# A change to a kernel

A Trainium2 kernel in raw Bass. Each change is traced through the code before it is run; then its result is given, and at the end why.

## The inputs

From the reference program:

~~~python
D_MODEL = 1024
BATCH = 1
SEQ = 256
DEPTH = 1
DEC_BATCH = 8
DEC_SEQ = 1
PAST_LEN = 2048
PAGE_SIZE = 128
EPS = 1e-6
GDN_HEADS = 8
GDN_DK = 128
GDN_DV = 128
CONV_W = 4
GDN_CHUNK = 64
MLA_HEADS = 8
Q_LORA = 512
KV_LORA = 512
NOPE_DIM = 128
ROPE_DIM = 64
V_DIM = 128
ROPE_THETA = 10000.0
Q_BLOCK = 128
MLA_SCALE = (NOPE_DIM + ROPE_DIM) ** -0.5
D_FF = 4 * D_MODEL
QKV_WIDTH = GDN_HEADS * (2 * GDN_DK + GDN_DV)
Z_WIDTH = GDN_HEADS * GDN_DV
LATENT_WIDTH = KV_LORA + ROPE_DIM
GATE_WIDTH = 2 * D_MODEL
OFF_Z = QKV_WIDTH
OFF_BETA = OFF_Z + Z_WIDTH
OFF_DECAY = OFF_BETA + GDN_HEADS
OFF_QDOWN = OFF_DECAY + GDN_HEADS
OFF_KVDOWN = OFF_QDOWN + Q_LORA
OFF_GATES = OFF_KVDOWN + LATENT_WIDTH
IN_WIDTH = OFF_GATES + GATE_WIDTH
IN_SPLITS = (OFF_Z, OFF_BETA, OFF_DECAY, OFF_QDOWN, OFF_KVDOWN, OFF_GATES)
kernel_name = 'hybrid_gdn_mla_gated_decoder_step'
~~~

The reference program's inputs, by name, type and shape:

~~~text
x_prompt: float32 [1, 256, 1024]
x_sample: float32 [8, 1, 1024]
cache_mla: float32 [1, 160, 128, 576]
state_gdn: float32 [1, 8, 8, 128, 128]
state_conv: float32 [1, 8, 3, 3072]
page_table: int32 [8, 16]
norm_mix: float32 [1, 1024]
w_in: float32 [1, 1024, 7248]
conv_w: float32 [1, 4, 3072]
a_log: float32 [1, 8]
dt_bias: float32 [1, 8]
gdn_norm: float32 [1, 128]
q_a_norm: float32 [1, 512]
w_uq: float32 [1, 512, 1536]
kv_a_norm: float32 [1, 512]
w_uk: float32 [1, 512, 1024]
w_uv: float32 [1, 512, 1024]
q_norm_nope: float32 [1, 128]
q_norm_rope: float32 [1, 64]
k_norm_nope: float32 [1, 128]
k_norm_rope: float32 [1, 64]
w_ya: float32 [1, 1024, 1024]
w_yb: float32 [1, 1024, 1024]
w_o: float32 [1, 1024, 1024]
norm_mlp: float32 [1, 1024]
w_up: float32 [1, 1024, 4096]
w_down: float32 [1, 4096, 1024]
~~~

## The kernel

This version passes the check below. Parts that the changes do not touch are left out, as marked.

~~~python
from contextlib import ExitStack
import numpy as np
import concourse.bass as bass
from concourse import mybir
F32 = mybir.dt.float32
F32R = mybir.dt.float32r
I32 = mybir.dt.int32
ALU = mybir.AluOpType
ACT = mybir.ActivationFunctionType
AX = mybir.AxisListType.X
RMAX = bass.bass_isa.ReduceOp.max
P = 128
D = 1024
TP = 256
NS = 8
T = TP + NS
KC = D // P
H = 8
EPS = 1e-6
SCALE = (128 + 64) ** -0.5
LAT = 512
ROPE = 64
# ... lines 23 to 25 left out
PAGES = PAST // PAGE
NT = NS * PAGES
NG = NT // 4
# ... lines 29 to 35 left out
FF = 4 * D
CH = 128
LEVELS = 7
_at = 0
def _col(n):
# ... lines 41 to 43 left out
    return slice(a, _at)
C_ID, C_BD, C_ROT, C_ONE = _col(P), _col(P), _col(P), _col(P)
# ... lines 46 to 86 left out
PR_CONV, PR_MIX, PR_QA, PR_KVA, PR_MLP, PR_GDN, PR_QN, PR_KN, PR_QR, PR_KR, PR_ALL = 0, 96, 104, 108, 112, 120, 121, 122, 123, 124, 125
# ... lines 88 to 97 left out
FRONT_A = ["ns", "rots", "qrow0", "qrow1", "rope0", "rope1", "qcol0", "qcol1", "rope2", "rope3", "rot0", "rot1", "rot2", "rot3", "snew"]
FRONT_A += [f"nope{h % 2 * H + h // 2}" for h in range(2 * H)]
for _j in range(H + 3):
    FRONT_A += ([f"sc{_j}"] if _j < H else []) + ([f"pv{_j - 3}"] if _j >= 3 else [])
FRONT_B = [f"row{k}" for k in range(6)] + [f"pt{h}" for h in range(H)]
# ... lines 103 to 108 stand in the diff
    return SIDE_B.index(name) + 1
def c_count(name):
    return SIDE_C.index(name) + 1
def pair_slot(i):
    k = i - B_START
    return divmod(k, B_SLOTS) if 0 <= k < HP * B_SLOTS else (None, None)
def side(name):
    return SIDE.index(name) + 1
def build(nc, I, O):
    C_in, ctx = I["consts"], ExitStack()
    with ctx:
        sems = {}
        def S(name):
            if name not in sems:
                sems[name] = ctx.enter_context(nc.semaphore(name))
            return sems[name]
# ... lines 125 to 137 left out
        xT, o = place("xT", [P, KC, T], F32, o)
# ... lines 139 to 146 left out
        rsq, o = place("rsq", [P, 3, T], F32, o)
        qeff, e = place("qeff", [P, NS, 5, 16], F32, taken["rsq"][0])
        idr, e = place("idr", [64, 64], F32R, e)
        assert e <= taken["rsq"][1]
# ... lines 151 to 153 left out
        ukh, o = place("ukh", [P, 4, D], F32R, o)
        ukl, o = place("ukl", [P, 4, D], F32R, o)
# ... lines 156 to 166 left out
        vtok, _ = place("vtok", [P, 2, D], F32, QH)
# ... lines 168 to 174 left out
        xtok, _ = place("xtok", [P, 3, D], F32, taken["ukh"][0])
        prow, _ = place("prow", [P, P], F32, taken["ukl"][0])
        assert o <= 212800, o
        ukf = [place("ukf0", [P, D], F32, taken["yb"][0])[0], place("ukf1", [P, D], F32, taken["yb"][0] + 4096)[0],
               place("ukf2", [P, D], F32, taken["qd"][0])[0], place("ukf3", [P, D], F32, ATT + 10 * LAT * 4)[0]]
# ... lines 180 to 295 left out
        zg, e = place("zg", [P, 24, T], F32, taken["ukh"][0])
# ... lines 297 to 311 left out
        ytok, o = place("ytok", [P, 3, D], F32, o)
# ... lines 313 to 315 left out
        ps = ctx.enter_context(nc.psum_tensor("ps", [P, 8, 512], F32))
# ... lines 317 to 335 left out
        NM = NP + NZ
        QP = KC + 32
        QM = QP + 24
# ... lines 339 to 367 left out
        def _(sp):
# ... lines 369 to 377 left out
            for n, parts in enumerate(front):
# ... lines 379 to 381 left out
                for at, src in parts:
                    dst = wraw[:, n % 4, at]
                    if isinstance(at, int):
                        dst = dst.rearrange("p (h e) -> p h e", h=src.shape[1])
                    sp.dma_start(dst, src).then_inc(S(f"w_landed{n % 4}"), 16)
# ... lines 387 to 395 left out
            def page(u, n):
                pg = sp.value_load(ptab[0:1, bass.ds(n, 1)] if not isinstance(n, int) else ptab[0:1, n:n + 1], min_val=0, max_val=I["cache_mla"].shape[1] - 1)
                rows_ = I["cache_mla"][0][bass.ds(pg, 1), :, :].rearrange("o p n -> p (o n)")
                sp.dma_start(clat[:, u, :], rows_[:, 0:LAT]).then_inc(S(f"pages_landed{u // 4}"), 16)
                sp.dma_start(crope[:, u, :], rows_[:, LAT:LW]).then_inc(S(f"pages_landed{u // 4}"), 16)
# ... lines 401 to 418 left out
            def pair_loads(b, k):
# ... lines 420 to 426 left out
                if k == 12:
                    sp.wait_ge(S("b_read"), b_count(f"rwB_{b}"))
                    sp.dma_start(pair_columns(O["conv_prompt"][0, 0], b), crow[0:3].rearrange("r (t c) n -> r t (c n)", t=3)).then_inc(S("conv_out"), 16)
                    sp.dma_start(pair_columns(O["conv_sample"][0, :, CONVW - 2, :], b), crow[3:11].rearrange("r (t c) n -> r t (c n)", t=3)).then_inc(S("conv_out"), 16)
                if k == 40:
                    sp.wait_ge(S("a_read"), a_count(f"s1_{b}"))
                    sp.dma_start(O["gdn_prompt"][0, 0, 2 * b:2 * b + 2].rearrange("h k v -> k h v"), st[:]).then_inc(S("gdn_out"), 16)
                if k == 43:
                    sp.wait_ge(S("a_read"), a_count(f"out3_{b}"))
                    for s_ in range(NS):
                        sp.dma_start(O["gdn_sample"][0, s_, 2 * b:2 * b + 2].rearrange("h k v -> k h v"), sst[:, s_]).then_inc(S("gdn_out"), 16)
# ... lines 438 to 447 left out
            def front_loads(i):
# ... lines 449 to 452 left out
                if i == F_NOPE + 6:
                    sp.wait_ge(S("b_read"), b_count("row5"))
                    for t in range(2):
                        sp.dma_start(O["rows_prompt"][0, 0, P * t:P * t + P, :], ltok[t][:]).then_inc(S("rows_out"), 16)
                    sp.dma_start(O["rows_sample"][0, :, 0, :], ltok[2][0:NS, :]).then_inc(S("rows_out"), 16)
# ... lines 458 to 463 left out
            sp.dma_start(O["conv_sample"][0, :, 0:CONVW - 2, :], I["state_conv"][0, :, 1:CONVW - 1, :]).then_inc(S("conv_shift"), 16)
            for i in range(2 * NT):
                n = (i - 3) // 2 + RING - 8
                if i % 8 == 3 and i >= 16 and n < NT:
# ... lines 468 to 477 left out
                if i == 2 * NT - 3:
                    z_load(2)
                    z_load(3)
            sp.wait_ge(S("half_done"), 2 * NT)
# ... lines 482 to 499 left out
            load_body(NM, 1, wyb, 0)
            load_body(NM, 2, wo, 0)
            with sp.Fori(0, 4) as i:
                load_body(NM, 3 + i, wup, 1024 * i)
# ... lines 504 to 513 stand in the diff
            sp.wait_ge(S("rows_out"), 48)
            sp.wait_ge(S("ab_landed"), 32)
        @block.gpsimd
        def _(g):
            nc.gpsimd.memset(wmisc[:], 0.0).then_inc(S("wmisc_clear"), 1)
# ... lines 519 to 524 left out
            def group(gg, y):
# ... lines 526 to 528 left out
                nc.gpsimd.tensor_tensor(gate[:], mhalf[0:1, 0, 0:1], mhalf[0:1, 0, 0:1], ALU.add)
# ... lines 530 to 533 left out
        def _(act):
# ... lines 535 to 547 left out
            def hi(n):
# ... lines 549 to 552 left out
                nc.scalar.activation(hi_of(n), wraw[:, n % 4], ACT.Copy).then_inc(S("w_hi"), 1)
            def square(out, src, sem):
                nc.scalar.activation(out, src, ACT.Square).then_inc(S(sem), 1)
            def sqrt(rows_, w):
                act.wait_ge(S("side_read"), w)
                nc.scalar.activation(rsq[0:rows_, 1], rsq[0:rows_, 0], ACT.Sqrt).then_inc(S("sqrt_done"), 1)
            act.wait_ge(S("acc_read"), KC)
            square(sq[:, 0:8, :], xT[:], "sq_ready")
# ... lines 561 to 564 left out
            act.wait_ge(S("acc_read"), KC + 4)
# ... lines 566 to 574 left out
            act.wait_ge(S("acc_read"), KC + 8)
# ... lines 576 to 579 left out
            act.wait_ge(S("acc_read"), KC + 16)
# ... lines 581 to 584 left out
            act.wait_ge(S("acc_read"), KC + 24)
# ... lines 586 to 588 left out
            act.wait_ge(S("acc_read"), KC + 28)
# ... lines 590 to 594 left out
            for h in range(0, H, 2):
                act.wait_ge(S("ukT_done"), h + 1)
                nc.scalar.activation(ukT[h], ps[:, 4 + h % 4, :], ACT.Copy).then_inc(S("ukT_act"), 1)
            def turned_page(n):
# ... lines 599 to 601 left out
                nc.scalar.activation(cTr[:, :, tokens(n)], trp, ACT.Copy).then_inc(S("ct_raw"), 1)
                act.wait_ge(S("ct_raw"), n + 1)
                wait(act, "half_done", 2 * (n - 1))
                nc.scalar.activation(cTh[:, n % 2], cTr[:, :, tokens(n)], ACT.Copy).then_inc(S("ct_hi"), 1)
            def squares(n, half_):
                k = 2 * n + half_
                act.wait_ge(S("half_done"), k + 1)
                if half_ == 0 and n % 4 == 0:
                    wait(act, "rk_ready", n // 4 - 1)
                wait(act, "ksq_ready", k - 1)
                for h in range(4):
                    i = nc.scalar.activation(ksq[:, half_, P * h:P * h + P], ps[:, k % 3, P * h:P * h + P], ACT.Square, accum_out=kss[:, n // 4 % 2, n % 4, 4 * half_ + h:4 * half_ + h + 1])
                i.then_inc(S("ksq_ready"), 1)
            def turned_rope(gg):
                act.wait_ge(S("rope_done"), gg + 1)
                wait(act, "qk_done", gg)
                nc.scalar.activation(rpT[:], ps[:, B_SUM, 0:2 * P], ACT.Copy).then_inc(S("rope_ready"), 1)
            def score_rows(gg):
                act.wait_ge(S("qk_done"), gg + 1)
                wait(act, "st_done", gg)
                nc.scalar.activation(prows[:], ps[:, B_SCORE, :], ACT.Copy).then_inc(S("ssb_ready"), 1)
# ... lines 623 to 630 left out
            def pair_high(jj):
# ... lines 632 to 634 left out
                nc.scalar.activation(bwh[:], braw[:, jj % 2], ACT.Copy).then_inc(S("bw_hi"), 1)
            def decay_steps(i):
# ... lines 637 to 646 left out
                if i == 2:
                    act.wait_ge(S("rw_clear"), 1)
                    nc.scalar.activation(rw[0:8, :], decay_raw[0:8, :], ACT.Sigmoid).then_inc(S("beta_ready"), 1)
# ... lines 650 to 654 left out
            def front_act(i):
                if F_NOPE <= i < F_NOPE + 6:
                    k = i - F_NOPE
                    rows_, c0, n_ = P if k < 4 else NS, LAT * (k % 2), LAT if k % 2 == 0 else ROPE
                    nc.scalar.activation(ltok[k // 2][0:rows_, c0:c0 + n_], rows_out(f"row{k}")[0:rows_, 0:n_], ACT.Copy).then_inc(S("b_read"), 1)
# ... lines 660 to 666 left out
                if 1 <= h < H + 1:
# ... lines 668 to 670 left out
                    nc.scalar.activation(pr[:, g_ % 3, 128:384], pr[:, g_ % 3, 128:384], ACT.Copy, scale=ls[:, g_, 1:2]).then_inc(S("p_ready"), 1)
                if 2 <= h < H + 2:
# ... lines 673 to 675 left out
                    nc.scalar.activation(pT[:, g_ % 2, :], rows_out(f"pt{g_}")[:, 0:384], ACT.Copy).then_inc(S("b_read"), 1)
            def pair_act(b, k):
                if k < 12 and k % 2 == 0 and 6 * b + k // 2 + 1 < 6 * HP:
                    pair_high(6 * b + k // 2 + 1)
                if k == 1:
                    nc.scalar.activation(csT[:].rearrange("p c n -> p (c n)"), rows_out(f"cs_{b}")[:, 0:144], ACT.Copy).then_inc(S("b_read"), 1)
                if k == 7:
                    nc.scalar.activation(crow[:, 0:4].rearrange("r c n -> r (c n)"), rows_out(f"rwA_{b}")[0:11, 0:512], ACT.Copy).then_inc(S("b_read"), 1)
                if k == 11:
                    nc.scalar.activation(crow[:, 4:6].rearrange("r c n -> r (c n)"), rows_out(f"rwB_{b}")[0:11, 0:256], ACT.Copy).then_inc(S("b_read"), 1)
# ... lines 686 to 703 left out
                if k == 16:
                    bank = rows_out(f"vt_{b}")
                    for w in range(4):
                        i = nc.scalar.activation(vt[:, w, :], bank[:, CH * w:CH * w + CH], ACT.Copy, scale=bg[:, w % 2, 2 * b + w // 2:2 * b + w // 2 + 1])
                    i.then_inc(S("b_read"), 1)
                if k == 20:
                    act.wait_ge(S("decay_exp"), 3 * b + 2)
                    bank = rows_out(f"kt_{b}")
                    for w in range(4):
                        i = nc.scalar.activation(kd[:, w, :], bank[:, CH * w:CH * w + CH], ACT.Copy, scale=colb[:, 1, w % 2, w // 2:w // 2 + 1])
                    i.then_inc(S("b_read"), 1)
                if 24 <= k < 34 and k % 2 == 0:
                    nc.scalar.activation(U_[:].rearrange("p u n -> p (u n)"), rows_out(f"ut{(k - 22) // 2}_{b}"), ACT.Copy).then_inc(S("b_read"), 1)
                if k == 25:
                    bank = rows_out(f"krow_{b}")
                    nc.scalar.activation(kst[:], bank[0:96, 0:P], ACT.Copy)
                    nc.scalar.activation(kraw[32:64], bank[32:64, 0:P], ACT.Copy).then_inc(S("b_read"), 1)
                if k == 27:
                    bank = rows_out(f"urow_{b}")
                    nc.scalar.activation(ust[:], bank[0:96, 0:P], ACT.Copy)
                    nc.scalar.activation(kraw[64:96], bank[64:96, 0:P], ACT.Copy).then_inc(S("b_read"), 1)
# ... lines 725 to 731 left out
            def z_high(i):
# ... lines 733 to 736 left out
                nc.scalar.activation(wh2[:, ns % 2], wraw2[:, i % 2], ACT.Copy).then_inc(S("w_hi"), 1)
            def beside(i):
# ... lines 739 to 741 left out
                elif i < B_START:
                    decay_steps(i - F_END)
                elif b is not None:
                    pair_act(b, k)
                elif i == 2 * NT - 8:
                    z_high(0)
                elif i == 2 * NT - 6:
                    z_high(1)
            turned_page(0)
            for n in range(NT):
                g, t = n // 4, n % 4
                if n + 1 < NT:
# ... lines 754 to 772 left out
            act.wait_ge(S("acc_read"), QP + 8)
            nc.scalar.activation(zg[:, 0:8, :], zg[:, 0:8, :], ACT.Silu).then_inc(S("z_ready"), 1)
            z_high(6)
            z_high(7)
            act.wait_ge(S("yb_part"), 1)
            nc.scalar.activation(prows[:, 0:256], ps[:, 6, 0:256], ACT.Copy).then_inc(S("yb_rows"), 1)
            z_high(8)
            z_high(9)
            act.wait_ge(S("ya_full"), 1)
# ... lines 782 to 787 stand in the diff
                nc.scalar.activation(wh2[:, ns % 2], wraw2[:, (ns - NM) % 4], ACT.Copy).then_inc(S("w_hi"), 1)
            for u in range(2):
# ... lines 790 to 805 stand in the diff
                for j in range(4):
                    act.wait_ge(S("chunk_done"), 4 * (NM + 12 + 2 * g + 1) + j + 1 + 16 * i)
                    if j == 0:
# ... lines 809 to 820 stand in the diff
            links = [0]
            def link(ins):
                links[0] += 1
                ins.then_inc(S("dve_link"), 1)
                v.wait_ge(S("dve_link"), links[0])
# ... lines 826 to 828 left out
            def acc(n, j, q, dst, norm=None):
                v.wait_ge(S("chunk_done"), 4 * n + j + 1)
                if norm is None:
                    V.tensor_copy(dst, ps[:, q % 4, 0:dst.shape[-1]]).then_inc(S("acc_read"), 1)
                else:
                    V.tensor_tensor(dst, ps[:, q % 4, 0:dst.shape[-1]], norm, ALU.mult).then_inc(S("acc_read"), 1)
            def rsqrt(name, rows_, dst, inv, k, scale=1.0, sem=None):
                b = 4 + (side(name) - 1) % 4
                v.wait_ge(S("side_done"), side(name))
                r = rsq[0:rows_]
                V.tensor_scalar(r[:, 0], ps[0:rows_, b, 0:T], inv, EPS, ALU.mult, ALU.add).then_inc(S("side_read"), 1)
# ... lines 840 to 843 left out
                link(V.tensor_scalar(r[:, 2], r[:, 2], -0.5, 1.5, ALU.mult, ALU.add))
                ins = V.scalar_tensor_tensor(dst, r[:, 1], scale, r[:, 2], ALU.mult, ALU.mult)
# ... lines 846 to 852 left out
            for c in range(KC):
                v.wait_ge(S("xT_done"), c + 1)
                V.tensor_copy(xT[:, c, :], ps[:, c % 4, 0:T]).then_inc(S("acc_read"), 1)
# ... lines 856 to 858 left out
            v.wait_ge(S("acc_read"), KC)
            link(V.tensor_tensor(xn[:], xT[:], par[:, PR_MIX:PR_MIX + KC].unsqueeze(2).to_broadcast([P, KC, T]), ALU.mult))
            split(xn[:], Ah[:], Al[:], "a_ready")
            lo(0)
            rsqrt("x_sum", P, rx[:], 1.0 / D, 1)
# ... lines 864 to 868 left out
            rsqrt("kv_sum", P, rsq[:, 1], 1.0 / LAT, 2)
            for c in range(4):
                i = V.scalar_tensor_tensor(kv[:, c, :], kv[:, c, :], par[:, PR_KVA + c:PR_KVA + c + 1], rsq[:, 1], ALU.mult, ALU.mult)
# ... lines 872 to 883 left out
            rsqrt("kr_sum", P, rsq[:, 1], 1.0 / ROPE, 3)
            V.scalar_tensor_tensor(krT[:], krT[:], par[:, PR_KR:PR_KR + 1], rsq[:, 1], ALU.mult, ALU.mult).then_inc(S("kr_scaled"), 1)
# ... lines 886 to 888 left out
            rsqrt("qd_sum", P, rsq[:, 1], 1.0 / 512, 4)
            for c in range(4):
                i = V.scalar_tensor_tensor(qd[:, c, :], qd[:, c, :], par[:, PR_QA + c:PR_QA + c + 1], rsq[:, 1], ALU.mult, ALU.mult)
# ... lines 892 to 898 left out
            V.tensor_tensor(rsq[:, 0], ps[:, 4 + (side("kr_rot") - 1) % 4, 0:T], consts[:, C_SIN], ALU.mult).then_inc(S("side_read"), 1)
            link(V.tensor_tensor(krT[:], krT[:], consts[:, C_COS], ALU.mult))
            v.wait_ge(S("side_read"), side("kr_rot"))
            V.tensor_tensor(krT[:], krT[:], rsq[:, 0], ALU.add).then_inc(S("kr_ready"), 1)
# ... lines 903 to 931 left out
            def score_parts(gg):
                v.wait_ge(S("st_done"), gg + 1)
                V.tensor_reduce(sparts[:, gg % 2].rearrange("p t a h -> p t (a h)"), stp.rearrange("p t (c n) -> p t n c", c=4)[:, :, 0:16, :], AX, ALU.add).then_inc(S("s_parts"), 1)
            def scaled(gg):
# ... lines 936 to 940 left out
                V.tensor_tensor(ssc[:, y], sparts[:, y, :, 1, :], ssc[:, y], ALU.add).then_inc(S("s_ready"), 1)
# ... lines 942 to 955 left out
            def probabilities(gg):
                v.wait_ge(S("pst_ready"), gg + 1)
                V.tensor_reduce(lall[:, gg:gg + 1, :].rearrange("p o h -> p (o h)"), pst[:, gg % 2, :, 0:8].rearrange("p t h -> p h t"), AX, ALU.add).then_inc(S("lall_done"), 1)
            def accumulate(gg):
                if gg % 4:
# ... lines 961 to 963 left out
                    V.scalar_tensor_tensor(lacc[:], lacc[:], asel[:, 0:1], ps[:, B_SUM, :], ALU.mult, ALU.add).then_inc(S("acc_done"), 1)
# ... lines 965 to 969 left out
            def latent_sum(s_):
                v.wait_ge(S("pvt_done"), s_ + 1)
                V.tensor_reduce(accT[:, s_:s_ + 1, :, :].rearrange("p o c h -> p (o c) h"), pvt.rearrange("p c (t n) -> p c n t", t=4)[:, :, 0:8, :], AX, ALU.add).then_inc(S("accT_ready"), 1)
# ... lines 973 to 986 left out
            def front_dve(i):
# ... lines 988 to 994 left out
                if i == 1:
# ... lines 996 to 999 left out
                    V.tensor_tensor(sample_heads(qr), sample_heads(qr), tmp, ALU.add).then_inc(S("qrs_ready"), 1)
# ... lines 1001 to 1017 left out
                if 6 <= i < 10:
# ... lines 1019 to 1022 left out
                    V.tensor_tensor(qr[:, p, 0:TP], qr[:, p, 0:TP], rtmp[:, p % 2, 0:TP], ALU.add).then_inc(S("qr_ready"), 1)
# ... lines 1024 to 1035 left out
                if F_NOPE <= i < F_NOPE + H:
                    for x, g, n_ in ((qn, PR_QN, 0), (kn, PR_KN, H)):
                        t = x[:, i - F_NOPE, 0:TP]
                        V.scalar_tensor_tensor(t, t, par[:, g:g + 1], a_bank(f"nope{n_ + i - F_NOPE}")[:, 0:TP], ALU.mult, ALU.mult).then_inc(S("a_read"), 1)
                h = i - F_ATT
                if 0 <= h < H:
# ... lines 1042 to 1044 left out
                    V.tensor_tensor(sc[:, h % 2, :], p_[:, 0:384], consts[:, C_NEG], ALU.add).then_inc(S("a_read"), 1)
# ... lines 1046 to 1089 left out
            def sample_conv(b):
                def tap(k):
                    rows_ = par[:, PR_CONV + 24 * k:PR_CONV + 24 * k + 24].rearrange("p (t c) -> p t c", t=3)
# ... lines 1093 to 1103 left out
            def newton(rows_, count, scale, sem):
# ... lines 1105 to 1111 left out
                split(x, lrh[0:rows_], lrl[0:rows_], sem)
# ... lines 1113 to 1121 left out
            def pair_dve(b, k):
# ... lines 1123 to 1143 left out
                if k == 13:
                    gs = bg[:, :, 32 + 2 * b:34 + 2 * b]
                    V.tensor_copy(colb[:, 0], gs)
                    V.tensor_tensor(colb[:, 1], eg[:, :, 0:TP].rearrange("p h (n i) -> p n h i", n=2)[:, :, :, CH - 1], gs, ALU.subtract).then_inc(S("decay_ready"), 1)
                if k == 14:
                    V.tensor_scalar(lr[0:4, 0], bank("l2r")[0:4, 0:T], 1.0, EPS, ALU.mult, ALU.add).then_inc(S("a_read"), 1)
# ... lines 1150 to 1220 left out
                if k == 24:
                    v.wait_ge(S("sample_ready"), 4 * b + 3)
                    link(V.tensor_tensor(small(6), small(6), small(5), ALU.mult))
                    V.tensor_tensor(oT[:, 2 * b:2 * b + 2, TP:T].rearrange("p h s -> p s h"), small(6), small(4), ALU.add).then_inc(S("sample_ready"), 1)
# ... lines 1225 to 1246 left out
                if k == 35:
                    V.tensor_copy(oT[:, heads, 0:CH], two("o0")).then_inc(S("a_read"), 1)
# ... lines 1249 to 1260 left out
                if k == 38:
                    V.tensor_copy(oT[:, heads, CH:TP], two("o1")).then_inc(S("a_read"), 1)
# ... lines 1263 to 1265 left out
                    V.tensor_tensor(st[:], st[:], two("s1"), ALU.add).then_inc(S("a_read"), 1)
# ... lines 1267 to 1270 left out
                if k == 42:
                    V.tensor_scalar(lr[0:2, 0], bank("osr")[0:2, 0:T], 1.0 / P, EPS, ALU.mult, ALU.add).then_inc(S("a_read"), 1)
# ... lines 1273 to 1283 left out
            def z_out(g):
                for j in range(4):
                    v.wait_ge(S("chunk_done"), 4 * (NP + 2 * g + 1) + j + 1)
                    V.tensor_tensor(zg[:, 4 * g + j, :], ps[:, j, 0:T], rx[:], ALU.mult).then_inc(S("acc_read"), 1)
            def beside(i):
# ... lines 1289 to 1291 left out
                elif i < B_START:
                    decay_steps(i - F_END)
                elif b is not None:
                    pair_dve(b, k)
                elif i == 2 * NT - 7:
                    z_low(0)
                elif i == 2 * NT - 5:
                    z_low(1)
            split_lo(0)
            for n in range(NT):
                g, t = n // 4, n % 4
                beside(2 * n)
                if n + 1 < NT:
# ... lines 1305 to 1314 left out
                if n == NT - 1:
# ... lines 1316 to 1319 left out
                if t == 3:
                    v.wait_ge(S("ksq_ready"), 2 * n + 2)
                    V.tensor_scalar(kss[:, g % 2], kss[:, g % 2], 1.0 / 128, EPS, ALU.mult, ALU.add).then_inc(S("ms_ready"), 1)
            def lo_at(ns, r):
                v.wait_ge(S("w_hi"), ns + 1 + 4 * r)
                V.tensor_tensor(wl2[:, ns % 2], wraw2[:, (ns - NM) % 4], wh2[:, ns % 2].bitcast(F32), ALU.subtract).then_inc(S("w_lo"), 1)
# ... lines 1326 to 1343 left out
            V.tensor_reduce(lfin[:, 0], lall[:].rearrange("p (s g) h -> p s h g", g=4), AX, ALU.add).then_inc(S("lpart_ready"), 1)
# ... lines 1345 to 1355 left out
            link(V.tensor_tensor(olat[:], olat[:], onew[:], ALU.add))
            v.wait_ge(S("lsum_done"), 1)
            link(V.tensor_tensor(lfin[:, 1].rearrange("p s h -> p (s h)"), ps[:, 5, 0:64], mfin[:, 2].rearrange("p s h -> p (s h)"), ALU.add))
# ... lines 1359 to 1362 left out
            V.tensor_tensor(oT[:], oT[:], zg[:, 0:8, :], ALU.mult).then_inc(S("ya_full"), 1)
# ... lines 1364 to 1374 left out
            lo_at(NM, 0)
            z_out(5)
            lo_at(NM + 1, 0)
            v.wait_ge(S("yb_hi"), 1)
            V.tensor_tensor(Al[:], yb[:], Ah[:].bitcast(F32), ALU.subtract).then_inc(S("yb_split"), 1)
            def row_newton(dst, k, sem):
                v.wait_ge(S("sqrt_done"), k)
                link(V.reciprocal(rsq[:, 1], rsq[:, 1]))
                link(V.tensor_tensor(rsq[:, 2], rsq[:, 1], rsq[:, 1], ALU.mult))
# ... lines 1384 to 1390 stand in the diff
                    out(4 * g + j, ps[:, j, 0:T])
            def gated_a(c, b_):
                V.tensor_tensor(mT[:, c, :], b_, zg[:, 8 + c, :], ALU.mult).then_inc(S("acc_read"), 1)
            def gated_b(c, b_):
                V.tensor_tensor(mtmp[:, c % 4, :], b_, zg[:, 16 + c, :], ALU.mult).then_inc(S("acc_read"), 1)
                v.wait_ge(S("acc_read"), QM + 8 + c + 1)
                V.tensor_tensor(mT[:, c, :], mT[:, c, :], mtmp[:, c % 4, :], ALU.add).then_inc(S("m_part"), 1)
            def residual(c, b_):
                V.tensor_tensor(xT[:, c, :], xT[:, c, :], b_, ALU.add).then_inc(S("acc_read"), 1)
            def split_m(g):
                v.wait_ge(S("m_part"), 4 * g + 4)
                cs = slice(4 * g, 4 * g + 4)
                split(mT[:, cs, :], Bh[:, cs, :], Bl[:, cs, :], "m_ready")
            def split_x2(g):
                v.wait_ge(S("acc_read"), QM + 16 + 4 * g + 4)
                cs = slice(4 * g, 4 * g + 4)
# ... lines 1407 to 1418 stand in the diff
            lo_at(NM, 2)
            merged(1, 1, gated_b)
            split_m(1)
            lo_at(NM + 1, 2)
            lo_at(NM + 2, 2)
            merged(2, 0, residual)
            lo_at(NM + 3, 2)
            split_x2(0)
            lo_at(NM, 3)
# ... lines 1428 to 1437 stand in the diff
                gg = 2 * i + g
                v.wait_ge(S("h_split"), gg + 2)
                v.wait_ge(S("acc_read"), QM + 24 + 4 * g + 4 + 8 * i)
                V.tensor_tensor(hsq[:], rel[:, g], rx[:].unsqueeze(1).to_broadcast([P, 4, T]), ALU.mult).then_inc(S("h_scaled"), 1)
                lo_at(ns, r)
                v.wait_ge(S("h_scaled"), gg + 1)
                V.tensor_tensor(hsq[:], hsq[:], hsq[:], ALU.mult).then_inc(S("hsq_ready"), 1)
                v.wait_ge(S("hsq_ready"), gg + 1)
                hs = bass.ds(4 * gg, 4)
                V.tensor_copy(Hh[:, hs, :], hsq[:]).then_inc(S("h_hi"), 1)
# ... lines 1448 to 1470 stand in the diff
            ident = consts[:, C_ID]
            ones = consts[:, C_ONE]
            def begin(name):
                k = side(name) - 1
# ... lines 1475 to 1477 left out
            def bank(q):
                if q >= 4:
                    pe.wait_ge(S("acc_read"), q - 3)
# ... lines 1481 to 1496 left out
            for c in range(KC):
                b = bank(c)
                for t in range(2):
                    nc.tensor.transpose(b[:, 128 * t:128 * t + 128], xtok[:, t, 128 * c:128 * c + 128], ident)
                nc.tensor.transpose(b[:, TP:T], xtok[0:NS, 2, 128 * c:128 * c + 128], ident[0:NS, 0:NS]).then_inc(S("xT_done"), 1)
            pe.wait_ge(S("params_landed"), 16 * 12)
            nc.tensor.transpose(begin("params")[:, 0:PR_ALL], prow[0:PR_ALL, :], ident[0:PR_ALL, 0:PR_ALL]).then_inc(S("side_done"), 1)
# ... lines 1504 to 1549 left out
            for n in (9, 10):
                pe.wait_ge(S("w_lo"), n + 1)
                for t in range(2):
                    out = bank(KC + 28 + 2 * (n - 9) + t)
                    tok = slice(128 * t, 128 * t + 128)
# ... lines 1555 to 1569 left out
            for h in range(H):
                if h >= 4:
                    pe.wait_ge(S("ukT_act" if h % 2 == 0 else "ukT_dve"), (h - 4) // 2 + 1)
                for c in range(4):
                    i = nc.tensor.transpose(ps[:, 4 + h % 4, 128 * c:128 * c + 128], ukf[c][:, 128 * h:128 * h + 128], ident)
                i.then_inc(S("ukT_done"), 1)
            pe.wait_ge(S("acc_read"), KC + 32)
            def transposes(n):
                pe.wait_ge(S(f"pages_landed{n // 4 % 3}"), 128 * (n // RING) + 128)
                wait(pe, "ct_raw", n)
                for c in range(4):
                    k = nc.tensor.transpose(trp[:, c, :], clat[:, n % RING, P * c:P * c + P], ident)
                k.then_inc(S("tr_done"), 1)
            def keys(n, half_):
                k, cols = 2 * n + half_, slice(512 * half_, 512 * half_ + 512)
                out = ps[:, k % 3, :]
                pe.wait_ge(S("ct_lo"), n + 1)
                wait(pe, "ksq_ready", k - 2)
# ... lines 1588 to 1600 left out
            def query_products(gg):
                s = gg // 4
                pe.wait_ge(S("ct_raw"), 4 * gg + 4)
# ... lines 1604 to 1635 left out
            def begin_b(name):
                wait(pe, "b_read", SIDE_B.index(name))
# ... lines 1638 to 1790 left out
            def front_pe(i):
# ... lines 1792 to 1821 left out
                if i == 4:
                    pe.wait_ge(S("a_read"), a_count("qrow1"))
                    for g in range(2):
                        p_ = begin_a(f"qcol{g}")
                        for c in range(4):
                            j = nc.tensor.transpose(p_[:, P * c:P * c + P], qrow[:, g, P * c:P * c + P], ident)
# ... lines 1828 to 1837 left out
                if F_NOPE <= i < F_NOPE + H:
                    pe.wait_ge(S("nope_split"), 1)
                    for n_ in (0, H):
                        h = n_ + i - F_NOPE
                        spread_row(f"nope{h}", 16, h, nrowh[:], nrowl[:], TP)
                if F_NOPE <= i < F_NOPE + 6:
                    k = i - F_NOPE
                    p_ = begin_b(f"row{k}")
                    t0, n_ = CH * (k // 2), CH if k < 4 else NS
                    if k % 2 == 0:
                        for c in range(4):
                            j = nc.tensor.transpose(p_[0:n_, 128 * c:128 * c + 128], kv[:, c, t0:t0 + n_], ident)
                    else:
                        j = nc.tensor.transpose(p_[0:n_, 0:ROPE], krT[0:ROPE, t0:t0 + n_], ident[0:ROPE, 0:ROPE])
                    b_done(j)
                h = i - F_ATT
                if 0 <= h < H:
# ... lines 1855 to 1857 left out
                    r = slice(64 * (h % 2), 64 * (h % 2) + 64)
# ... lines 1859 to 1862 left out
                if 2 <= h < H + 2:
                    pe.wait_ge(S("p_ready"), h - 1)
                    p_ = begin_b(f"pt{h - 2}")
                    for j in range(3):
                        k = nc.tensor.transpose(p_[:, 128 * j:128 * j + 128], pr[:, (h - 2) % 3, 128 * j:128 * j + 128], ident)
                    b_done(k)
                if h >= 3:
                    g_ = h - 3
                    pe.wait_ge(S("b_read"), b_count(f"pt{g_}"))
                    p_, hd = begin_a(f"pv{g_}"), slice(128 * g_, 128 * g_ + 128)
# ... lines 1873 to 1875 left out
            def beside(i):
# ... lines 1877 to 1879 left out
                if i == B_START - 1:
# ... lines 1881 to 1883 left out
                    for n in range(2):
                        j = nc.tensor.transpose(p_[:, 64 * n:64 * n + 64], rw[:, CH * n:CH * n + CH], ident[0:64, 0:64])
# ... lines 1886 to 1889 left out
            for n in range(NT):
# ... lines 1891 to 1893 left out
                if n + 1 < NT:
# ... lines 1895 to 1904 left out
                    latent_columns(g // 4 - 1)
                if n == NT - 1:
                    score_columns(g)
                beside(2 * n + 1)
                keys(n, 1)
# ... lines 1910 to 1919 stand in the diff
                    for kc in range(4):
                        w_hi, w_lo = wh2[:, ns % 2, kc, 128 * j:128 * j + 128], zl[:, i % 2, kc, 128 * j:128 * j + 128]
                        mm(out, w_hi, mh[:, kc, :], start=i % 2 == 0 and kc == 0, stop=False)
                        mm(out, w_hi, ml[:, kc, :], start=False, stop=False)
# ... lines 1924 to 1939 left out
            def sample_value_columns():
                pe.wait_ge(S("yb_rows"), 1)
                for g in range(2):
                    k = nc.tensor.transpose(ps[:, 7, P * g:P * g + P], prows[:, P * g:P * g + P], ident)
                k.then_inc(S("yb_sample"), 1)
            for i in range(NZ):
                ks = slice(4 * (i % 2), 4 * (i % 2) + 4)
# ... lines 1947 to 1959 left out
            def unit_at(ns, r, mh, ml, first, last, drained=None, bank0=0):
                pe.wait_ge(S("w_lo"), ns + 1 + 4 * r)
                for j in range(4):
                    if first and drained is not None:
                        pe.wait_ge(S("acc_read"), drained + j)
# ... lines 1965 to 1971 left out
            def body(ns, r, q0, mh, ml, beside=None):
                for u in range(4):
                    ks = slice(4 * (u % 2), 4 * (u % 2) + 4)
                    unit_at(ns + u, r, mh[:, ks], ml[:, ks], u % 2 == 0, u % 2 == 1, q0 + 2 * u - 3)
                    if beside:
                        beside(u)
            pe.wait_ge(S("ya_ready"), 1)
            body(NM, 0, QM, Bh, Bl)
            pe.wait_ge(S("yb_split"), 1)
# ... lines 1981 to 1997 stand in the diff
                    pe.wait_ge(S("h_split"), 2)
            pe.wait_ge(S("h_split"), 1)
# ... lines 2000 to 2018 stand in the diff
OUTPUTS = [("y_prompt", (1, TP, D)), ("y_sample", (NS, 1, D)), ("rows_prompt", (1, 1, TP, LW)), ("gdn_prompt", (1, 1, H, P, P)),
           ("conv_prompt", (1, 1, CONVW - 1, 3 * D)), ("rows_sample", (1, NS, 1, LW)), ("gdn_sample", (1, NS, H, P, P)),
           ("conv_sample", (1, NS, CONVW - 1, 3 * D))]
def kernel(**inputs):
# ... lines 2023 to 2027 left out
    I = {n: nc.dram_tensor(n, a.shape, mybir.dt.from_np(a.dtype), kind="ExternalInput").ap() for n, a in arrays.items()}
    O = {n: nc.dram_tensor(n, shape, F32, kind="ExternalOutput").ap() for n, shape in OUTPUTS}
    build(nc, I, O)
    r = run_bass_kernel_spmd(nc, [arrays], core_ids=[0])
    return tuple(r.results[0][n] for n, _ in OUTPUTS)
~~~

## The check

Each version is built for the chip and then run in the instruction-level simulator with its race detector on. The run must end, and the outputs must be finite and agree with the reference within bounds. A version can fail by a data race, a semaphore race, a deadlock, NaN or inf, wrong values, a read of memory that it has not written, or a refusal by the build. The simulator fills memory that was never written with NaN and refuses most reads of bytes that still belong to an earlier tile. The race detector takes semaphore waits and drains, with what follows from them, as order. Queue order serves between TensorE's matmuls and transposes, except in the row-tile case below; on another engine it does not order a compute instruction's write after an earlier compute instruction's read, whatever the distance. It also counts as data races, when nothing orders them, two engines on one PSUM bank and 32-partition quadrant, reads included; two matmuls from different row tiles of one tiling mode into one bank and quadrant; and two Pool instructions in which different Q7 cores both read or both write the same 16 partitions, the cores being counted from each operand's start partition. A wait on an engine's compute instruction covers its earlier compute instructions. Most reads of SBUF or PSUM bytes last written under another tensor's name are refused, padding included.

## Change 1, to the kernel above

~~~diff
--- before.py
+++ after.py
@@ -103,6 +103,8 @@
 SIDE_A = FRONT_A + ["bg"] + [f"{n}_{b}" for b in range(HP) for n in PAIR_A]
 SIDE_B = FRONT_B + [f"{n}_{b}" for b in range(HP) for n in PAIR_B]
 SIDE_C = ["x2_sum"] + [f"y{k}" for k in range(6)]
+def y_bank(k):
+    return k if k < 3 else (3, 0, 1)[k - 3]
 def a_count(name):
     return SIDE_A.index(name) + 1
 def b_count(name):
@@ -504,10 +506,20 @@
             for g in range(2):
                 for u in range(8):
                     load(NM + u % 4, 7 + 2 * g + u // 4, wdn[:, 4 * u:4 * u + 4, 512 * g:512 * g + 512])
-            sp.wait_ge(S("c_read"), len(SIDE_C))
-            sp.dma_start(O["y_prompt"][0].rearrange("(t p) n -> p t n", p=P), ytok[:, 0:2, :]).then_inc(S("y_out"), 16)
-            sp.dma_start(O["y_sample"].rearrange("b s n -> (b s) n"), ytok[0:NS, 2, :]).then_inc(S("y_out"), 16)
-            sp.wait_ge(S("y_out"), 32)
+            def y_out(t, half_):
+                cols = slice(512 * half_, 512 * half_ + 512)
+                dst = O["y_prompt"][0, P * t:P * t + P, cols] if t < 2 else O["y_sample"].rearrange("b s n -> (b s) n")[:, cols]
+                sp.dma_start(dst, ytok[0:P if t < 2 else NS, t, cols]).then_inc(S("y_out"), 16)
+            sp.wait_ge(S("c_read"), 1 + 3)
+            for t in range(3):
+                y_out(t, 0)
+            sp.wait_ge(S("c_read"), 1 + 4)
+            y_out(0, 1)
+            sp.wait_ge(S("y_act"), 1)
+            y_out(1, 1)
+            sp.wait_ge(S("c_read"), 1 + 5)
+            y_out(2, 1)
+            sp.wait_ge(S("y_out"), 16 * 6)
             sp.wait_ge(S("conv_shift"), 16)
             sp.wait_ge(S("conv_out"), 32 * HP)
             sp.wait_ge(S("gdn_out"), 16 * 9 * HP)
@@ -782,6 +794,8 @@
             nc.scalar.activation(Bh[:], oT[:], ACT.Copy).then_inc(S("ya_hi"), 1)
             z_high(10)
             z_high(11)
+            act.wait_ge(S("acc_read"), QP + 16)
+            nc.scalar.activation(zg[:, 8:16, :], zg[:, 8:16, :], ACT.Sigmoid).then_inc(S("gates_ready"), 1)
             def hi_at(ns, r):
                 act.wait_ge(S(f"w_landed{(ns - NM) % 4}"), landed_later(ns, r))
                 act.wait_ge(S("chunk_done"), 4 * (ns - 1) + 16 * r)
@@ -790,16 +804,20 @@
                 hi_at(NM + u, 0)
             act.wait_ge(S("yb_ready"), 1)
             nc.scalar.activation(Ah[:], yb[:], ACT.Copy).then_inc(S("yb_hi"), 1)
+            hi_at(NM + 2, 0)
             act.wait_ge(S("acc_read"), QP + 24)
-            nc.scalar.activation(zg[:, 8:24, :], zg[:, 8:24, :], ACT.Sigmoid).then_inc(S("gates_ready"), 1)
+            nc.scalar.activation(zg[:, 16:24, :], zg[:, 16:24, :], ACT.Sigmoid).then_inc(S("gates_ready"), 1)
+            hi_at(NM + 3, 0)
+            for u in range(2):
+                hi_at(NM + u, 1)
             def body_hi(r):
                 for u in range(4):
                     hi_at(NM + (u + 2) % 4, r + (u + 2) // 4)
-            body_hi(0)
             body_hi(1)
             body_hi(2)
             act.wait_ge(S("acc_read"), QM + 24)
             nc.scalar.activation(xsq[:], xT[:], ACT.Square).then_inc(S("xsq_ready"), 1)
+            hi_at(NM + 2, 3)
             act.wait_ge(S("c_read"), c_count("x2_sum"))
             nc.scalar.activation(rsq[:, 1], rsq[:, 0], ACT.Sqrt).then_inc(S("sqrt_done"), 1)
             def relu_group(g, i):
@@ -809,12 +827,16 @@
                         act.wait_ge(S("h_split"), 2 * i + g + 1)
                     nc.scalar.activation(rel[:, g, j, :], ps[:, j, 0:T], ACT.Relu).then_inc(S("acc_read"), 1)
             with act.Fori(0, 4) as i:
-                for g in range(2):
-                    hi_at(NM + 2 * g + (2 if g == 0 else -2), (3 if g == 0 else 4) + i)
-                    relu_group(g, i)
-                    hi_at(NM + 2 * g + (3 if g == 0 else -1), (3 if g == 0 else 4) + i)
-            for n in range(2, 16):
+                relu_group(0, i)
+                hi_at(NM + 3, 3 + i)
+                hi_at(NM, 4 + i)
+                relu_group(1, i)
+                hi_at(NM + 1, 4 + i)
+                hi_at(NM + 2, 4 + i)
+            for n in range(3, 16):
                 hi_at(NM + n % 4, 7 + n // 4)
+            act.wait_ge(S("c_done"), c_count("y4"))
+            nc.scalar.activation(ytok[:, 1, 512:1024], ps[:, y_bank(4)], ACT.Copy).then_inc(S("y_act"), 1)
         @block.vector
         def _(v):
             V = nc.vector
@@ -1384,7 +1406,6 @@
                 link(V.tensor_tensor(rsq[:, 2], rsq[:, 2], rsq[:, 0], ALU.mult))
                 link(V.tensor_scalar(rsq[:, 2], rsq[:, 2], -0.5, 1.5, ALU.mult, ALU.add))
                 V.tensor_tensor(dst, rsq[:, 1], rsq[:, 2], ALU.mult).then_inc(S(sem), 1)
-            v.wait_ge(S("gates_ready"), 1)
             def merged(r, g, out):
                 for j in range(4):
                     v.wait_ge(S("chunk_done"), 4 * (NM + 4 * r + 2 * g + 1) + j + 1)
@@ -1407,12 +1428,14 @@
                 link(V.tensor_tensor(x2n[:, cs, :], xT[:, cs, :], par[:, PR_MLP + 4 * g:PR_MLP + 4 * g + 4].unsqueeze(2).to_broadcast([P, 4, T]), ALU.mult))
                 split(x2n[:, cs, :], Ah[:, cs, :], Al[:, cs, :], "h_split")
             lo_at(NM + 2, 0)
+            v.wait_ge(S("gates_ready"), 1)
             merged(0, 0, gated_a)
             lo_at(NM + 3, 0)
             lo_at(NM, 1)
             merged(0, 1, gated_a)
             lo_at(NM + 1, 1)
             lo_at(NM + 2, 1)
+            v.wait_ge(S("gates_ready"), 2)
             merged(1, 0, gated_b)
             lo_at(NM + 3, 1)
             split_m(0)
@@ -1428,10 +1451,13 @@
             merged(2, 1, residual)
             split_x2(1)
             lo_at(NM + 1, 3)
-            def c_bank(name):
-                v.wait_ge(S("c_done"), c_count(name))
-                return ps[:, 4 + SIDE_C.index(name) % 4]
-            V.tensor_scalar(rsq[:, 0], c_bank("x2_sum")[:, 0:T], 1.0 / D, EPS, ALU.mult, ALU.add).then_inc(S("c_read"), 1)
+            def y_half(k):
+                t, rows_ = k % 3, P if k % 3 < 2 else NS
+                v.wait_ge(S("c_done"), c_count(f"y{k}"))
+                V.tensor_copy(ytok[0:rows_, t, 512 * (k // 3):512 * (k // 3) + 512], ps[0:rows_, y_bank(k)]).then_inc(S("c_read"), 1)
+            v.wait_ge(S("c_done"), c_count("x2_sum"))
+            V.tensor_scalar(rsq[:, 0], ps[:, 4, 0:T][:, 0:T], 1.0 / D, EPS, ALU.mult, ALU.add).then_inc(S("c_read"), 1)
+            lo_at(NM + 2, 3)
             row_newton(rx[:], 7, "x2_rstd")
             v.wait_ge(S("x2_rstd"), 1)
             def hidden(g, i, ns, r):
@@ -1448,23 +1474,22 @@
                 v.wait_ge(S("h_hi"), gg + 1)
                 V.tensor_tensor(Hl[:, hs, :], hsq[:], Hh[:, hs, :].bitcast(F32), ALU.subtract).then_inc(S("h_split"), 1)
             with v.Fori(0, 4) as i:
-                lo_at(NM + 2, 3 + i)
                 hidden(0, i, NM + 3, 3 + i)
                 lo_at(NM, 4 + i)
                 hidden(1, i, NM + 1, 4 + i)
+                lo_at(NM + 2, 4 + i)
             for g in range(2):
                 for u in range(8):
-                    n = 8 * g + u + 2
+                    n = 8 * g + u + 3
                     if n < 16:
                         lo_at(NM + n % 4, 7 + n // 4)
+                    if g == 1 and 1 <= u < 4:
+                        y_half(u - 1)
                 for j in range(4):
                     v.wait_ge(S("chunk_done"), 4 * (NM + 28 + 8 * g + 7) + j + 1)
                     V.tensor_tensor(xT[:, 4 * g + j, :], xT[:, 4 * g + j, :], ps[:, 4 * g + j, 0:T], ALU.add).then_inc(S("acc_read"), 1)
-            for k in range(6):
-                b_ = c_bank(f"y{k}")
-                t = k // 2
-                rows_ = P if t < 2 else NS
-                V.tensor_copy(ytok[0:rows_, t, 512 * (k % 2):512 * (k % 2) + 512], b_[0:rows_]).then_inc(S("c_read"), 1)
+            y_half(3)
+            y_half(5)
         @block.tensor
         def _(pe):
             mm = nc.tensor.matmul
@@ -1910,10 +1935,11 @@
             def z_unit(i, mh, ml):
                 ns = NP + i
                 pe.wait_ge(S("w_lo"), ns + 1)
-                if i == 0:
-                    pe.wait_ge(S("ksq_ready"), 2 * NT)
-                    pe.wait_ge(S("ct_raw"), NT)
-                for j in range(4):
+                for j in ((3, 1, 2, 0) if i == 0 else range(4)):
+                    if i == 0 and j == 3:
+                        pe.wait_ge(S("ct_raw"), NT)
+                    elif i == 0:
+                        pe.wait_ge(S("ksq_ready"), max(k + 1 for k in range(2 * NT) if k % 3 == j))
                     if i >= 2 and i % 2 == 0:
                         pe.wait_ge(S("acc_read"), QP + 4 * (i // 2 - 1) + j + 1)
                     out = ps[:, j, 0:T]
@@ -1981,17 +2007,12 @@
             body(NM, 1, QM + 8, Ah, Al)
             pe.wait_ge(S("m_ready"), 1)
             body(NM, 2, QM + 16, Bh, Bl, lambda u: pe.wait_ge(S("m_ready"), 2) if u == 0 else None)
-            def begin_c(name):
-                k = SIDE_C.index(name)
-                if k >= 4:
-                    pe.wait_ge(S("c_read"), k - 3)
-                return ps[:, 4 + k % 4]
             def c_done(k):
                 k.then_inc(S("c_done"), 1)
             def first_up(u):
                 if u == 0:
                     pe.wait_ge(S("xsq_ready"), 1)
-                    b = begin_c("x2_sum")
+                    b = ps[:, 4]
                     for c in range(KC):
                         k = mm(b[:, 0:T], ones, xsq[:, c, :], start=c == 0, stop=c == KC - 1)
                     c_done(k)
@@ -2000,19 +2021,25 @@
             body(NM, 3, QM + 24, Ah, Al, first_up)
             with pe.Fori(1, 4) as i:
                 body(NM, 3 + i, QM + 24 + 8 * i, Ah, Al)
+            def y_turned(half_):
+                if half_ == 1:
+                    pe.wait_ge(S("c_read"), 1 + 3)
+                for c in range(4):
+                    pe.wait_ge(S("acc_read"), QM + 56 + 4 * half_ + c + 1)
+                    for t in range(3):
+                        k6, n_ = 3 * half_ + t, P if t < 2 else NS
+                        k = nc.tensor.transpose(ps[0:n_, y_bank(k6), 128 * c:128 * c + 128], xT[:, 4 * half_ + c, CH * t:CH * t + n_], ident)
+                        if c == 3:
+                            c_done(k)
             for g in range(2):
                 for u in range(8):
                     if g == 0:
                         pe.wait_ge(S("h_split"), 2 + u + 1)
                     unit_at(NM + u % 4, 7 + 2 * g + u // 4, Hh[:, 4 * u:4 * u + 4], Hl[:, 4 * u:4 * u + 4], u == 0, u == 7,
                             QM + 56 - 3 if g == 0 else None, 4 * g)
-            pe.wait_ge(S("acc_read"), QM + 64)
-            for k6 in range(6):
-                b, t = begin_c(f"y{k6}"), k6 // 2
-                n_ = P if t < 2 else NS
-                for c in range(4):
-                    k = nc.tensor.transpose(b[0:n_, 128 * c:128 * c + 128], xT[:, 4 * (k6 % 2) + c, CH * t:CH * t + n_], ident)
-                c_done(k)
+                    if g == 1 and u == 1:
+                        y_turned(0)
+            y_turned(1)
 INPUTS = ["x_prompt", "x_sample", "cache_mla", "state_gdn", "state_conv", "page_table", "norm_mix", "w_in", "conv_w", "a_log",
           "dt_bias", "gdn_norm", "q_a_norm", "w_uq", "kv_a_norm", "w_uk", "w_uv", "q_norm_nope", "q_norm_rope", "k_norm_nope",
           "k_norm_rope", "w_ya", "w_yb", "w_o", "norm_mlp", "w_up", "w_down"]
~~~

### Trace

1. Hunks in order.
- `y_bank`: y0,y1,y2 go to PSUM banks 0,1,2; y3,y4,y5 go to banks 3,0,1.
- SP: six output DMAs gated by `c_read` 4, 5, 6 and `y_act` 1; `y_out` 96.
- ACT: the gate sigmoid is split into `zg[:, 8:16]` and `zg[:, 16:24]`; `hi_at` calls move; `relu_group` moves; a copy of y4 is added.
- DVE: `gates_ready` waits 1 and 2; `y_half`; `lo_at(NM + 2, 3)` moves earlier; y0..y2 copies sit inside the last weight loop.
- PE: first z unit takes banks in order 3,1,2,0 with separate waits; x2_sum stays in bank 4; `y_turned(0)` after down unit g=1,u=1; `y_turned(1)` at the end.

2. Gates. ACT waits `acc_read` QP+16, which `z_out(3)` supplies. Only z units up to 7 are needed, and `z_high` up to 11 is already issued. Then `hi_at` for units 0 and 1 (numbered from NM), `Ah`, and `hi_at(NM + 2, 0)`, which needs unit 0 finished. Unit 0 on PE needs `acc_read` QM-3+j = QP+21+j, from `z_out(5)`, plus `ya_ready`. None needs the second sigmoid. `hi_at(NM, 1)` needs unit 2, whose banks need `acc_read` QM+1+j from `merged(0,0,gated_a)`, needing `gates_ready` 1: already given. `gated_b` reads `zg[16:24]` only after `gates_ready` 2. No cycle, and each sigmoid precedes its reader.

3. Order of `w_hi`: units 0,1,2,3,4,5, then `body_hi(1)` 6..9, `body_hi(2)` 10..13, then 14. Loop i=0: 15,16,17,18; i=3: 27,28,29,30. The tail starts at n=3, unit 31. DVE: 14 before the loop, then 15,16,17,18 per trip, and its tail begins at n=3. The two sequences match.

4. Could the up loop lock? `relu_group(0,0)` needs units 12 and 13, whose weights are ready. `hi_at` for 14 waits for unit 12, which needs `xsq_ready`, issued before it. DVE `lo_at` 14 follows the `c_read` increment and precedes `row_newton`; ACT gives `w_hi` 14 before waiting on `c_read`. `hidden(0,0)` makes `lo` 15, then unit 15 runs, then `relu_group(1,0)`. At i=1, `relu_group(0,1)` needs units 16 and 17 and `h_split` 3, all available. The last trip is the same with 28 and 29. No deadlock is found there.

5. First z unit. Bank 3 waits `ct_raw` NT. With 2*NT key halves, each of banks 0..2 waits for the largest k with k%3 equal to its number, plus one. These cover the ACT square reads of each bank. `chunk_done` is counted for unit 0 in another bank order, but `z_out(0)` waits for unit 1, which runs in ordinary order. This stands on the printed readers.

6. Does `y_turned(0)` find its banks drained? `acc_read` stands at QM+24 after the residual, and 4 trips of 8 relus bring QM+56. DVE then adds `ps[:, 4 * g + j, 0:T]` for g=0: j=0 reads bank 0 and gives QM+57, j=1 bank 1 gives QM+58, j=2 bank 2 gives QM+59, j=3 bank 3 gives QM+60.
PE for c=0 waits `acc_read` QM+56+0+0+1 = QM+57. It then transposes t=0 into bank 0, t=1 into bank 1, and t=2 into bank 2, columns 0..127. QM+57 says only that bank 0 was read. Banks 1 and 2 are still to be read by DVE's j=1 and j=2 adds.

7. Does another wait on PE cover those adds? Before `y_turned(0)` PE passed unit g=1,u=1, with `w_lo` for down unit n=9. In DVE's g=0 loop, n = u+3 for u=0..7, so n=3..10; n=9 and n=10 are split before the adds. The first `lo_at` after the adds is n=11 at g=1,u=0, needed only by PE unit u=3. So `w_lo` does not cover them. `drained` is None for g=1, and those units write banks 4..7. `h_split` is waited only in g=0. `c_read` is waited only for half 1. ACT's `hi_at` waits on `chunk_done`, not on DVE's adds. Lines 1965 to 1971 inside `unit_at` are unprinted; its printed waits give nothing.
The old code had `acc_read` QM+64 before any transpose, into banks 4..7 and then reused ones after `c_read`. That single wait covered all eight adds and is now gone.
So the transpose into `ps[0:128, 1, 0:128]` and DVE's read of `ps[:, 1, 0:264]` are unordered: the same bytes, and the same bank and quadrants. The Trainium skill's PSUM page says TensorE write and VectorE read on one bank and quadrant at once is a collision. Bank 2 at t=2 has the same fault, on partitions 0..7.

8. For c=1 (QM+58), bank 2 is again open until QM+59. For c=2 banks 0..2 are covered.

9. `y_turned(1)`: `c_read` 4 covers x2_sum and the y0, y1, y2 copies, so banks 0 and 1 are free; bank 3's add precedes QM+61. `xT[4..7]` are each waited for by c. ACT reads bank 0 after `c_done` 6, by when y4's last transpose is complete; y5 is in bank 1. That half is ordered.

10. Counts. `c_count("y0")` is 2, and PE gives 2,3,4 at c=3 for t=0,1,2. `y_half(0..2)` wait 2,3,4. `y_half(3)` waits 5, ACT waits 6, `y_half(5)` waits 7. SP's `c_read` 5 is y3 and 6 is y5, with y4 under `y_act`. Six DMAs give 96. `ytok` is now written during the down units; its neighbours in SBUF are on unprinted lines, so nothing is concluded from that.

11. Weighing. Waits and counts elsewhere hold, and no cycle appears. The finding of step 6 needs no unlucky count: the order is absent in the program on every schedule, even though two down units normally give DVE time to finish, so values would likely be right. A race detector that works from semaphores should report PE's c=0 transpose into bank 1 against DVE's j=1 add. The forecast is a data race.

Verdict before the run: it fails with a data race (chance of passing: 8 in 100).

### Result

The version failed with a data race.

~~~text
PsumBankConflict: PSUM bank conflict (core 0): PE WRITE(ps) and the earlier DVE READ(ps) both use PSUM bank 1, partitions 0-31, and nothing orders them: the earlier instruction is DVE instruction #1495 and engine PE is only synchronized with DVE instructions through #1494.
Prior Instruction I-9488 : DVE TensorTensor wait:S[chunk_done]>=234 out=[dt.float32@xT_set+264:[[2112, 128], [1, 264]]] in=[dt.float32@xT_set+264:[[2112, 128], [1, 264]], dt.float32@ps_set+512:[[4096, 128], [1, 264]]] op=AluOpType.add  update:S[acc_read]++1
Current Instruction I-19695 :  PE Matmult out=[dt.float32@ps_set+512:[[4096, 128], [1, 128]]] in=[dt.float32@consts_sb_set:[[2778, 128], [1, 128]], dt.float32@xT_set+128:[[2112, 128], [1, 128]]] start_tensor_calc=True stop_tensor_calc=True is_transpose=True tile_size=(128, 128) tile_position=(0, 0) 
~~~

## Trying a fix

Step 6 found it: DVE #1495 is the j=1 add reading bank 1, giving QM+58, and PE's transpose writes that bank synchronized only through #1494, the QM+57 add. The repair must make `y_turned(0)` wait for QM+59, covering banks 0 to 2, before its first transpose.

~~~diff
--- before.py
+++ after.py
@@ -2025,4 +2025,6 @@
                 if half_ == 1:
                     pe.wait_ge(S("c_read"), 1 + 3)
+                else:
+                    pe.wait_ge(S("acc_read"), QM + 56 + 3)
                 for c in range(4):
                     pe.wait_ge(S("acc_read"), QM + 56 + 4 * half_ + c + 1)
~~~

QM+59 orders the adds of banks 0, 1 and 2 before every transpose of the first half; the per-column wait still covers `xT[:, 3]`. DVE makes these adds before any `y_half`, and PE already supplied their chunks, so no cycle arises. The second half is covered by `c_read` 4 and QM+61. The main remaining risk is a hidden fault from writing `ytok` earlier, since its neighbours in SBUF are on left-out lines. Chance of passing: 80 in 100.

The patched version passed the check.

The run confirms, in the simulator and not on a chip, that QM+59 ends the conflict. The patch cures the fault. The cause says "must make `y_turned(0)` wait for QM+59" before its first transpose, but that is sufficient, not necessary: the first transpose into bank 0 needs QM+57, bank 1 QM+58, bank 2 QM+59. The single wait also holds the first transposes into banks 0 and 1 behind adds that read other banks. The `ytok` doubt rested on left-out lines; no hunk was tested alone.

## Why change 1 failed

The deciding rule comes from the stated check: a TensorE write must be ordered after the last VectorE read of the same PSUM bank and quadrant. In the first half, the wait that follows the input chunk `xT[c]` orders the data read and the adds on banks 0 to c, not the adds on all three banks written.

Before the change, `pe.wait_ge(S("acc_read"), QM + 64)` stood ahead of all the output transposes and covered every add.

The PSUM page of the Trainium skill makes the rule real: a TensorE write beside a VectorE read on one bank and quadrant raises `PSUM_COLLISION` and can spoil the read. A chip would be harmed only if the accesses overlap or PE overtakes the add. The down units in between make this unlikely, but nothing forbids it (not run).

The trace in hindsight. The forecast was right. Steps 6 and 7 decided it: step 6 set QM+57 against three output banks, and step 7 showed that neither `w_lo` nor another printed wait covers the j=1 add. Two details of step 4 are false. Unit 12 does not need `xsq_ready`: `body` calls `first_up` after `unit_at`, so PE waits for it after unit 12 and before unit 13. And the last trip's `relu_group(0, 3)` waits `chunk_done` at `4 * (NM + 13) + j + 1 + 48`, which means units 24 and 25. Units 28 and 29 are the first down units, whose weights that trip only prepares. The conclusion that the loop does not lock is unaffected. Step 8's bank 2 case at c=1 is not named by the message, and the patched version removes it too. The patched version's pass settles, for the checker, the doubts about the gates, the up loop and the second half in steps 2, 4, 9 and 10. Step 5 rested on the printed readers, step 7 on the printed waits in `unit_at`, and step 10 left the placement of `ytok` open. The remark that values would likely be right is a guess, not run.

To carry over. When one wait on a whole batch is split into a wait per input chunk, check each of these waits also against the last access by another engine to every PSUM bank that its step writes, since an output may go to banks whose drains come later in the count.
